# A change to a kernel

A Trainium2 kernel in Tile. Each change is traced through the code before it is run; then its result is given, and at the end why.

## The inputs

From the reference program:

~~~python
D_MODEL = 1024
BATCH = 1
SEQ = 256
DEPTH = 2
GRID_W = 64
CTX_LEN = 256
HEAD_DIM = 64
DIFF_HEADS = 4
DIFF_V_DIM = 2 * HEAD_DIM
WIN_Q_HEADS = 8
WIN_KV_HEADS = 2
WINDOW = 128
WIN_BLOCK = 128
Q_BLOCK = 128
ROPE_BASE = 10000.0
DIFF_QK_W = DIFF_HEADS * 2 * HEAD_DIM
DIFF_VW = DIFF_HEADS * DIFF_V_DIM
WIN_Q_W = WIN_Q_HEADS * HEAD_DIM
WIN_KV_W = WIN_KV_HEADS * HEAD_DIM
Q_W = DIFF_QK_W + WIN_Q_W
KV_W = DIFF_QK_W + DIFF_VW + 2 * WIN_KV_W
ATTN_PROJ_W = Q_W + KV_W
MIX_W = DIFF_VW + WIN_Q_W
HYENA_ORDER = 2
SHORT_CONV = 3
FILTER_EMB = 33
FILTER_HID = 64
FILTER_OUT_SCALE = 0.05
DECAY_TARGET = 1e-2
FAST_DECAY_PCT = 0.3
SLOW_DECAY_PCT = 1.5
N_EXPERTS = 16
N_GROUPS = 4
EXPERTS_PER_GROUP = N_EXPERTS // N_GROUPS
TOP_K = 2
EXPERT_FF = 1024
MOE_BLOCK = 128
LN_EPS = 1e-5
DEEPNORM_ALPHA = (2 * DEPTH) ** 0.25
DEEPNORM_BETA = (8 * DEPTH) ** -0.25
NEG_INF = -1e30
kernel_name = 'hybrid_diffattn_wingqa_hyena_groupmoe'
~~~

The reference program's inputs, by name, type and shape:

~~~text
x: float32 [1, 256, 1024]
c: float32 [1, 1024]
ctx: float32 [1, 256, 1024]
c_ctx: float32 [1024]
mod_w: float32 [2, 1024, 6144]
mod_b: float32 [2, 6144]
ln_g: float32 [2, 2, 1024]
ln_b: float32 [2, 2, 1024]
attn_w_in: float32 [1, 1024, 2304]
attn_lambda: float32 [1, 4, 64]
attn_subln_g: float32 [1, 128]
attn_sink: float32 [1, 8]
attn_w_out: float32 [1, 1024, 1024]
hy_w_in: float32 [1, 1024, 3072]
hy_conv_w: float32 [1, 3, 3072]
hy_conv_b: float32 [1, 3072]
hy_ffn_w_in: float32 [1, 33, 64]
hy_ffn_w_hid: float32 [1, 2, 64, 64]
hy_ffn_b: float32 [1, 3, 64]
hy_sin_freq: float32 [1, 3, 64]
hy_ffn_w_out: float32 [1, 64, 4096]
hy_skip: float32 [1, 2, 1024]
hy_w_out: float32 [1, 1024, 1024]
router_w: float32 [1024, 16]
router_bias: float32 [16]
exp_w_gate: float32 [2, 16, 1024, 1024]
exp_w_up: float32 [2, 16, 1024, 1024]
exp_w_down: float32 [2, 16, 1024, 1024]
~~~

## The kernel

This version passes the check below. Parts that the changes do not touch are left out, as marked.

~~~python
import math
from contextlib import ExitStack
import concourse.bass as bass
import concourse.tile as tile
from concourse import mybir
F32 = mybir.dt.float32
F32R = mybir.dt.float32r
BF16 = mybir.dt.bfloat16
I32 = mybir.dt.int32
AF = mybir.ActivationFunctionType
ALU = mybir.AluOpType
AX = mybir.AxisListType
ET = mybir.EngineType
PSUM = bass.MemoryType.PSUM
DRAM = bass.MemoryType.DRAM
N, D, NE, FF = 256, 1024, 16, 1024
KC = D // 128
ALPHA = 4 ** 0.25
EPS = 1e-5
LAM_INIT = 0.8 - 0.6 * math.exp(0.0)
NEG = -1e30
# ... lines 22 to 30 stand in the diff
MOD_DVE = {(1, 0), (2, 0), (2, 1), (3, 0)}
# ... lines 32 to 43 stand in the diff
IOTAS = [32, 64, 128]
MAGIC = 12582912.0
C_HI = 6.28125
C_LO = 2 * math.pi - 6.28125
PI_F = 3.1415925
OI = 0
# ... lines 50 to 57 left out
def emit(tc, I, O):
# ... lines 59 to 61 left out
    with es:
        cp = es.enter_context(tc.tile_pool(name="cp", bufs=1))
# ... lines 64 to 66 left out
        dram = es.enter_context(tc.tile_pool(name="dram", bufs=1, space=DRAM))
# ... lines 68 to 75 left out
        def mbank(i=None):
# ... lines 77 to 79 left out
            return miscp.tile([128, 512], F32, name=f"mis{i}", tag=f"mis{i}")
        slots = {"turn": RING - 1, "more": 0}
        def wtile(i=None):
            if i is None:
                slots["turn"] = (slots["turn"] + 1) % (RING + slots["more"])
                i = slots["turn"] - RING
            if i < 0:
                return ring.tile([128, 2048], F32, name="w", tag="w")
            return slots["pool"].tile([128, 2048], F32, name=f"w{i}", tag=f"w{i}")
# ... lines 89 to 101 stand in the diff
            n = 1
            for s in shape:
                n *= s
            v = t[:, :n]
            if len(shape) == 2:
                v = v.rearrange("p (a b) -> p a b", a=shape[0])
            if cond is None:
                sp.dma_start(out=v, in_=src)
            else:
                sp.dma_start(out=v, in_=src, cond=cond)
            return v
        def r_(ap):
            return ap.bitcast(F32R)
        def split(v, hi, lo, eng=None):
            act.activation(r_(hi), v, AF.Copy)
            (eng or dve).tensor_tensor(out=r_(lo), in0=v, in1=hi, op=ALU.subtract)
        flip = [0]
        def evac(out, in_, eng=None):
            if eng is None:
                flip[0] ^= 1
                eng = "a" if flip[0] else "v"
            if eng == "a":
                act.activation(out, in_, AF.Copy)
            else:
                dve.tensor_copy(out, in_)
        blob = cp.tile([128, BKEEP], F32, name="blob")
        ident = blob[:, OI:OI + 128]
# ... lines 129 to 137 left out
        xs = cp.tile([128, 2, D], F32, name="xs")
# ... lines 139 to 153 left out
        def setup(ip):
# ... lines 155 to 198 left out
            lp = ip.tile([128, 2, 64], F32, name="lp")
# ... lines 200 to 206 left out
        mdram = dram.tile([2, 4, 8, 128], F32, name="mdram")
# ... lines 208 to 235 left out
        sums = {}
        def mod_fin(l, s, bank):
# ... lines 238 to 246 left out
            if s == 2:
                g2 = mcol(l, 5)
# ... lines 249 to 260 left out
        def mod_first():
            for h in range(2):
                bank = abank()
                for i in range(4):
# ... lines 265 to 268 left out
                    for k in range(2):
                        for v in range(2):
                            j = 2 * k + v
                            pe.matmul(bank[32 * j:32 * j + 32, :], cz[:, 2 * i + k, :], w[:, k, v], start=(i == 0), stop=(i == 3),
                                      tile_position=(0, 32 * j))
# ... lines 274 to 304 left out
        def ln_core(r, xn, e=0, halves=1):
            mv, rs = ln_stats(r, e)
            w_ = D // halves
            for h in range(halves):
                s_ = slice(w_ * h, w_ * h + w_)
                dve.tensor_scalar(out=xn[:, s_], in0=r[:, s_], scalar1=mv[:, 0:1], scalar2=rs, op0=ALU.subtract, op1=ALU.mult)
        def transpose_affine(dstT, xn, sc, sh, t, bank=mbank):
# ... lines 312 to 329 left out
        def out_weights(src):
            return [load(src[256 * i:256 * i + 256, :].rearrange("(k p) n -> p k n", p=128), [2, 1024]) for i in range(4)]
        def stage_h2():
            return hp.tile([128, 2, D], F32, name="h2", tag="h2")
        def mixer_tail(l, stage, mixT, wout, R):
            g1b, G2, B2 = (mod_bc(stage, l, v, nm, sp) for v, nm in enumerate(("g1b", "G2", "B2")))
# ... lines 336 to 342 stand in the diff
            dve.memset(rws, 0.0)
            dve.tensor_tensor(out=rws[:, :, 0:16], in0=rw, in1=ca[:, :, None].to_broadcast([128, KC, NE]), op=ALU.mult)
            lcol = stage.tile([128, 1], F32, name="lcol", tag="lcol")
            dve.memset(lcol, 0.0)
            for kc in range(KC):
                pe.matmul(lg[0:16, 256:257], rw[:, kc, :], cb[:, kc:kc + 1], start=(kc == 0), stop=(kc == KC - 1))
            dve.tensor_copy(lcol[0:16, :], lg[0:16, 256:257])
            def project(t, banks, kh):
                for kc, hf in kh:
# ... lines 352 to 354 left out
            def normalize(t, banks):
                r = rr_[t]
                for hf in range(2):
                    s_ = slice(512 * hf, 512 * hf + 512)
# ... lines 359 to 361 left out
                ln_core(r, xs[:, t, :], halves=2)
            def logits(t, engs):
                for c0 in range(0, KC, 4):
                    tb = mbank()
                    for dc in range(c0, c0 + 4):
                        pe.transpose(tb[:, 128 * (dc - c0):128 * (dc - c0) + 128], xs[:, t, 128 * dc:128 * dc + 128], ident)
                    evac(xnT[:, c0:c0 + 4, 128 * t:128 * t + 128], tb.rearrange("p (a b) -> p a b", a=4), engs[c0 // 4])
                for c0 in range(0, KC, 4):
# ... lines 370 to 376 stand in the diff
                pool.tensor_tensor(out=h2[:, t, :], in0=xs[:, t, :], in1=G2, op=ALU.mult)
                return pool.tensor_tensor(out=h2[:, t, :], in0=h2[:, t, :], in1=B2, op=ALU.add).ins
            rr_ = [stage.tile([128, D], F32, name=f"lnr{t}", tag=f"lnr{t}") for t in range(2)]
            lng, lnb = (row_bc(stage, I[nm][l, 0:1, :], nm, sp) for nm in ("ln_g", "ln_b"))
            prj = [[abank(), abank()] for _ in range(2)]
            project(0, prj[0], [(kc, hf) for kc in range(KC) for hf in range(2)])
            normalize(0, prj[0])
            h2_ops(0)
            m = project(1, prj[1], [(kc, hf) for hf in range(2) for kc in range(KC)])
# ... lines 386 to 393 left out
            with tc.issue_after(last):
                for t in range(2):
                    pool.tensor_tensor(out=xs[:, t, :], in0=xs[:, t, :], in1=lng, op=ALU.mult)
                    pool.tensor_tensor(out=xs[:, t, :], in0=xs[:, t, :], in1=lnb, op=ALU.add)
            def T(name, shape):
                return stage.tile(shape, F32, name=name, tag=name, bufs=1)
            mx = T("r_mx", [128, 2])
            dve.tensor_reduce(out=mx, in_=lg[:, 0:32].rearrange("p (t e) -> p t e", t=2), axis=AX.X, op=ALU.max, negate=True)
            e_ = rp.tile([128, 2, 16], F32, name="r_e", tag="r_e", bufs=1)
# ... lines 403 to 408 stand in the diff
            for t in range(2):
                dve.scalar_tensor_tensor(out=se[:, t, :], in0=e_[:, t, :], scalar=rsum[:, t:t + 1], in1=rb, op0=ALU.mult, op1=ALU.add)
            s4 = se.rearrange("p t (g a b) -> p t g a b", g=4, a=2)
            hi, ps = T("r_hi", [128, 2, 4, 2]), T("r_ps", [128, 2, 4, 2])
            hh, pm = T("r_hh", [128, 2, 4]), T("r_pm", [128, 2, 4])
            dve.tensor_tensor(out=hi, in0=s4[:, :, :, :, 0], in1=s4[:, :, :, :, 1], op=ALU.max)
            dve.tensor_tensor(out=ps, in0=s4[:, :, :, :, 0], in1=s4[:, :, :, :, 1], op=ALU.add)
            dve.tensor_tensor(out=hh, in0=hi[:, :, :, 0], in1=hi[:, :, :, 1], op=ALU.add)
# ... lines 417 to 447 left out
            ws = rp.tile([128, 2], F32, name="r_ws", tag="r_ws", bufs=1)
# ... lines 449 to 455 left out
                dve.tensor_tensor(out=R["wt"], in0=sc, in1=ws[:, :, None].to_broadcast([128, 2, 16]), op=ALU.mult)
            def permute(mp):
# ... lines 458 to 463 left out
                dve.tensor_scalar(out=R["ints"][:, 0], in0=ki, scalar1=4, scalar2=511, op0=ALU.arith_shift_right, op1=ALU.bitwise_and)
                dve.tensor_scalar(out=R["ints"][:, 1], in0=ki, scalar1=15, scalar2=15, op0=ALU.bitwise_and, op1=ALU.bitwise_xor)
# ... lines 466 to 468 left out
                num = mp.tile([128, 16], F32, name="s_num", tag="s_num", bufs=1)
                dve.tensor_copy(num, R["ints"][:, 1])
                dve.tensor_tensor(out=Q, in0=num[:, :, None].to_broadcast([128, 16, 16]), in1=i16[:, None, :].to_broadcast([128, 16, 16]),
                                  op=ALU.is_equal)
                for nm in ("rank", "wt"):
                    dve.tensor_tensor(out=big, in0=R[nm][:, :, None, :].to_broadcast([128, 2, 16, 16]),
                                      in1=Q[:, None].to_broadcast([128, 2, 16, 16]), op=ALU.mult)
# ... lines 476 to 485 stand in the diff
                ts.append(load(src(nm, i), [2, 1024], cond, len(ts) if new else None))
                if len(ts) == most:
                    break
            return ts
        def hots(mp, tb_, base, S, between=None):
# ... lines 491 to 497 stand in the diff
                dve.tensor_scalar(out=rb_, in0=rank[:, :, 0], scalar1=-float(base), scalar2=None, op0=ALU.add)
                rk = [rb_[:, t:t + 1] for t in range(2)]
            for t in range(2):
                dve.tensor_scalar(out=Pu[:, t, :], in0=io[:, 0:S], scalar1=rk[t], scalar2=None, op0=ALU.is_equal)
            if between:
                between()
            for t in range(2):
                dve.tensor_scalar(out=Pw[:, t, :], in0=io, scalar1=rk[t], scalar2=wt[:, t],
                                  op0=ALU.is_equal, op1=ALU.mult)
            return Pu, Pw
# ... lines 508 to 519 stand in the diff
                G = 128 // S
                nn = D // G
                gb = turn_mis(E)
                for t in range(2):
                    for j in range(G):
                        pe.matmul(gb[S * j:S * j + S, 0:nn], Pu[:, t, :], E["h2"][:, t, nn * j:nn * j + nn],
                                  start=(t == 0), stop=(t == 1), tile_position=(0, S * j))
                evac(xg[:, 0:nn], gb[:, 0:nn], "v")
                tb = turn_mis(E)
                nb = nn // 128
                for b in range(nb):
                    pe.transpose(tb[:, 128 * b:128 * b + 128], xg[:, 128 * b:128 * b + 128], ident)
                evac(xeT.rearrange("p (j b) s -> p b j s", b=nb), tb[:, 0:nn].rearrange("p (b j s) -> p b j s", b=nb, s=S), "v")
            else:
                for c0 in range(0, KC, 4):
                    gb = turn_mis(E)
                    for dc in range(c0, c0 + 4):
# ... lines 537 to 543 stand in the diff
            evac(PT, tb[:, 0:N], "v")
# ... lines 545 to 612 stand in the diff
                fl = dict(start=(kc == 0), stop=(kc == KC - 1))
                for (base, S) in sw:
                    xeT = xe_of(E, base, S)
                    G = 128 // S
                    nn = 1024 // G
                    for m in range(2):
                        w = E["w"][2 * i + m][:, k, :]
                        if S == 128:
                            for hf in range(2):
                                pe.matmul(A[base][2 * m + hf], xeT[:, kc, :], w[:, 512 * hf:512 * hf + 512], **fl)
                        else:
                            for j in range(G):
                                pe.matmul(A[base][m][S * j:S * j + S, 0:nn], xeT[:, kc, :], w[:, nn * j:nn * j + nn],
                                          tile_position=(0, S * j), **fl)
# ... lines 627 to 651 stand in the diff
                touch_silu()
            sw, bank = CL[cls], E["bank"] + E["mis"]
            A = {base: bank[4 * bi:4 * bi + (4 if S == 128 else 2)] for bi, (base, S) in enumerate(sw)}
            i0, i1 = 4 * part // parts, 4 * (part + 1) // parts
# ... lines 656 to 733 stand in the diff
                    return (R["rank"][:, :, 0:1], R["wt"][:, :, 0:1]) if p == 0 else (R["rankP"][:, :, rnk(p):rnk(p) + 1], R["wtP"][:, :, rnk(p):rnk(p) + 1])
                def branch(n, cls, run, sure=False):
                    if cls == [32] and not sure:
                        with tc.If(n > 0):
                            run(32)
                    elif len(cls) == 1:
                        run(cls[0])
                    else:
                        k = 2 if len(cls) > 3 else 1
                        with tc.If(n <= cls[k - 1]) as a:
                            branch(n, cls[:k], run, sure)
# ... lines 745 to 764 stand in the diff
                    xg[p] = mp.tile([128, 256], F32, name="xge", tag="xge", bufs=1), mp.tile([128, 2, 128], F32, name="Pwe", tag="Pwe", bufs=1)
                    gb = turn_mis(E)
                    for t in range(2):
                        dve.tensor_scalar(out=Pu[:, t, :], in0=iot[32][:, 0:32], scalar1=rank[:, t], scalar2=None, op0=ALU.is_equal)
                        for j in range(4):
                            pe.matmul(gb[32 * j:32 * j + 32, 0:256], Pu[:, t, :], h2[:, t, 256 * j:256 * j + 256],
                                      start=(t == 0), stop=(t == 1), tile_position=(0, 32 * j))
                    for t in range(2):
                        dve.tensor_scalar(out=xg[p][1][:, t, :], in0=iot[32], scalar1=rank[:, t], scalar2=wt[:, t], op0=ALU.is_equal, op1=ALU.mult)
                    evac(xg[p][0], gb[:, 0:256], "v")
                def gather_b(p, E, eng="v"):
                    nxt[p] = mp.tile([128, 1024], F32, name="xe0", tag="xe0", bufs=1)
                    tb = turn_mis(E)
                    for b in range(2):
                        pe.transpose(tb[:, 128 * b:128 * b + 128], xg[p][0][:, 128 * b:128 * b + 128], ident)
                    evac(nxt[p][:, 0:256].rearrange("p (j b s) -> p b j s", b=2, s=32), tb[:, 0:256].rearrange("p (b j s) -> p b j s", b=2, s=32), eng)
                def gather_c(p, E):
# ... lines 782 to 797 stand in the diff
                    if p == 0:
# ... lines 799 to 822 stand in the diff
                            gather_b(p + 1, E)
# ... lines 824 to 842 stand in the diff
                        gather_b(p + 1, E)
# ... lines 844 to 850 stand in the diff
                if l == 0:
                    for t in range(2):
                        ln_core(xs[:, t, :], xs[:, t, :], 1)
        hp = es.enter_context(tc.tile_pool(name="hp", bufs=1))
        def hm(shape, nm):
            return hp.tile(shape, F32, name=nm, tag="h2")
        rp = es.enter_context(tc.tile_pool(name="rp", bufs=1))
        def routing_tables():
            r = {nm: rp.tile([128, 2, 16], F32, name=nm, tag=nm, bufs=2) for nm in ("rank", "wt", "rankP", "wtP")}
            r["sort"] = rp.tile([128, 3, 16], F32, name="sort", tag="sort")
            r["ints"] = rp.tile([128, 3, 16], I32, name="ints", tag="ints", bufs=2)
            return r
        R = routing_tables()
        mixT = hm([128, KC, N], "mixT")
        with tc.tile_pool(name="s0", bufs=1) as s0:
            hT = s0.tile([128, KC, 512], F32, name="hT0")
# ... lines 867 to 907 left out
            def proj(c0, width, toks, fin):
                st = {}
                def piece(t):
# ... lines 911 to 915 left out
                    bank = abank()
# ... lines 917 to 968 left out
                sums = sm.tile([128, 2], F32, name="sums")
# ... lines 970 to 993 left out
                sums = sm.tile([128, 2], F32, name="sums")
# ... lines 995 to 1081 left out
            for hh in range(2):
                tb = mbank()
                for h in range(2 * hh, 2 * hh + 2):
                    for qc in range(2):
                        c0 = 256 * (h - 2 * hh) + 128 * qc
# ... lines 1087 to 1090 left out
        if True:
            wo = out_weights(I["attn_w_out"][0])
            rmore = more_ring(0)
            with tc.tile_pool(name="s0b", bufs=1, reuse_waits="tile") as s0b:
                h2, first = mixer_tail(0, s0b, mixT, wo, R)
# ... lines 1096 to 1098 left out
        def filt_mlp():
# ... lines 1100 to 1113 left out
            hid = zT
            kdim = 33
            for a in range(3):
# ... lines 1117 to 1129 left out
                hid, kdim = h, 64
# ... lines 1131 to 1135 left out
        def spec_loads(o, q):
            c0 = FQ * q
# ... lines 1138 to 1147 left out
        def filt_spec(o, q):
            hs, FF = fl_state["hs"], fl_state["FF"]
            c0 = FQ * q
# ... lines 1151 to 1167 left out
        def filler(p):
            if p == 0:
                filt_mlp()
                spec_loads(*oq[0])
            for i in [i for i, p_ in enumerate(FILL) if p_ == p]:
                filt_spec(*oq[i])
                if i + 1 < len(oq):
                    spec_loads(*oq[i + 1])
        def win_tile(s, i, slot=None):
            return load(wi[512 * i:512 * i + 512, 512 * s:512 * s + 512].rearrange("(k p) n -> p k n", p=128), [4, 512], slot=slot)
        with tc.tile_pool(name="fp", bufs=1, reuse_waits="tile", side="right") as fp:
            wi = I["hy_w_in"][0]
# ... lines 1180 to 1186 stand in the diff
        if True:
            hTh = hm([128, KC, N], "hTh")
            with tc.tile_pool(name="s1a", bufs=1) as sa:
                x1T = sa.tile([128, 2, D], F32, name="x1T")
                vT = sa.tile([128, 2, D], F32, name="vT")
                scr = {nm: sa.tile([128, 2, 512], F32, name=nm) for nm in ("ed", "su", "ms", "md")}
                hT = sa.tile([128, KC, N], F32, name="hT1", tag="hT1")
                hTl = sa.tile([128, KC, N], F32, name="hTl", tag="x2c")
                wsp = {}
                def win_loads(s):
                    ws = [win_tile(s, i) if s or i >= NAHEAD else ws0[i] for i in range(2)]
# ... lines 1198 to 1211 left out
                gb = sa.tile([128, 2, D], F32, name="gb", tag="Y", bufs=2)
# ... lines 1213 to 1222 left out
                def win(s):
                    for cc in range(4):
                        ch = 4 * s + cc
                        b = abank()
                        for kc in range(KC):
                            w = [w_[:, kc % 4, 128 * cc:128 * cc + 128] for w_ in wsp[s][kc // 4]]
                            low = (hTl if s < 4 else x2_[1])[:, kc, :]
# ... lines 1230 to 1247 left out
                def fwd(src, sp_, s):
                    s_ = slice(512 * s, 512 * s + 512)
# ... lines 1250 to 1266 left out
                    Y = sa.tile([128, 2, 2, 512], F32, name="Y", tag="Y", bufs=2)
# ... lines 1268 to 1270 left out
                def inv1(Y, s):
                    s_ = slice(512 * s, 512 * s + 512)
# ... lines 1273 to 1314 left out
            with tc.tile_pool(name="s1b", bufs=1, reuse_waits="tile") as s1b:
# ... lines 1316 to 1357 left out
    iw = np.concatenate([g(a).T / 256 for a in eo for g in (np.cos, lambda a: -np.sin(a))], 1)
# ... lines 1359 to 1376 left out
    arrays, I = {}, {}
# ... lines 1378 to 1381 left out
        I[name] = nc.dram_tensor(f"in_{name}", a.shape, mybir.dt.from_np(a.dtype), kind="ExternalInput").ap()
# ... lines 1383 to 1387 left out
~~~

## The check

Each version is built for the chip and then run in the instruction-level simulator with its race detector on. The run must end, and the outputs must be finite and agree with the reference within bounds. A version can fail by a data race, a semaphore race, a deadlock, NaN or inf, wrong values, a read of memory that it has not written, or a refusal by the build. The simulator fills memory that was never written with NaN and refuses most reads of bytes that still belong to an earlier tile. Tile gives a tile its slot at its first write; tiles of one tag take their slots in the order in which the code first writes them, while other ready work may be reordered; a deadlock over slots is found when the kernel is built.

## Change 1, to the kernel above

~~~diff
--- before.py
+++ after.py
@@ -22,9 +22,12 @@
 BIG = 1e30
 PAD = -3e38
 RING = 12
-MORE = [4, 6]
-ORDER = [4, 1, 6, 3, 5, 10, 0, 8, 2, 9, 7, 11, 12, 13]
-FILL = [3, 4, 5, 6, 7, 9, 10, 12]
+MORE = [3, 5]
+DENSE = 2
+ORDER = [2, 3, 4, 5, 6, 7, 8, 9, 10, 11, 12, 13]
+NPOS = 2 + len(ORDER)
+PIECES = {1 + i: (i // 4, i // 2 % 2, i % 2) for i in range(4 * DENSE)}
+FILL = [7, 8, 9, 10, 10, 11, 11, 12]
 MODS = (12, 34)
 MLAG = 2
 RLAG = 3
@@ -32,12 +35,9 @@
 PARTS = {0: 4, 1: 2}
 PARTSD = {0: 2, 1: 2}
 FIRST = 4
-MANY = 3
-WIDE = [128, 256]
-RARE = [p for p in range(2, 16) if ORDER[p - 2] > 9]
-AHEAD = [15, 15]
+RARE = [p for p in range(2, NPOS) if ORDER[p - 2] > 9]
+AHEAD = [NPOS - 1, NPOS - 1]
 NAHEAD = 1
-TURN = 11
 WPOOL = [[]] * 6
 WSPLIT = [1, 2, 3, 4, 5]
 FQ = 256
@@ -89,13 +89,16 @@
         def more_ring(l):
             pool_ = tc.tile_pool(name=f"ring{l}", bufs=1, reuse_waits="tile")
             slots["pool"] = pool_.__enter__()
-            return pool_
+            xp = tc.tile_pool(name=f"xp{l}", bufs=1, reuse_waits="tile")
+            slots["xp"] = xp.__enter__()
+            return xp, pool_
         def all_slots(n):
             slots["more"] = n
             slots["turn"] = RING + n - 1
         def less_ring(pool_):
             all_slots(0)
-            pool_.__exit__(None, None, None)
+            for p_ in pool_:
+                p_.__exit__(None, None, None)
         def load(src, shape, cond=None, slot=None):
             t = wtile(slot)
             v = t
@@ -336,7 +339,7 @@
             early = expert_loads(l, 0, most=MORE[l], new=True)
             all_slots(MORE[l])
             ca, cb = fold[:, l, 0], fold[:, l, 1]
-            xnT = stage.tile([128, KC, N], F32, name="xnT", tag="hT")
+            xnT = slots["xp"].tile([128, KC, N], F32, name="xnT", tag="xnT")
             h2 = stage_h2()
             lg = abank()
             rws = stage.tile([128, KC, 32], F32, name="rws", tag="rws")
@@ -370,7 +373,7 @@
                     for j in range(4):
                         pe.matmul(lg[32 * j:32 * j + 32, 128 * t:128 * t + 128], rws[:, c0 + j, :], xnT[:, c0 + j, 128 * t:128 * t + 128],
                                   start=(c0 == 0), stop=(c0 > 0), tile_position=(0, 32 * j))
-                lp = xnT[:, 0, 128 * t:128 * t + 128]
+                lp = stage.tile([128, 128], F32, name="lp", tag="lp", bufs=2)
                 dve.tensor_scalar(out=lp, in0=lg[:, 128 * t:128 * t + 128], scalar1=lcol, scalar2=None, op0=ALU.add)
                 pe.matmul(lg[:, 272 + 16 * t:288 + 16 * t], lp, gsum, start=True, stop=True)
             def h2_ops(t):
@@ -403,6 +406,9 @@
             ssum = T("r_s", [128, 2])
             for t in range(2):
                 act.activation(e_[:, t, :], lg[:, 16 * t:16 * t + 16], AF.Exp, bias=mx[:, t:t + 1], accum_out=ssum[:, t:t + 1])
+            for kc in range(KC):
+                act.activation(xnT[:, kc, :], xnT[:, kc, :], AF.Identity, bias=cb[:, kc:kc + 1], scale=ca[:, kc:kc + 1])
+            R["h2T"] = xnT
             rsum = rp.tile([128, 2], F32, name="r_rs", tag="r_rs", bufs=1)
             dve.reciprocal(rsum, ssum)
             se = T("r_se", [128, 2, 16])
@@ -476,10 +482,11 @@
                     dve.tensor_reduce(out=R[nm + "P"], in_=big, axis=AX.X, op=ALU.add)
             R["permute"], R["weights"] = permute, weights
             return h2, first
+        def expert_of(l, nm, idx):
+            return I[nm][l, idx] if isinstance(idx, int) else I[nm][l, bass.ds(idx, 1)].rearrange("o k f -> (o k) f")
         def expert_loads(l, idx, cond=None, have=(), most=12, new=False):
             def src(nm, i):
-                a = I[nm][l, idx] if isinstance(idx, int) else I[nm][l, bass.ds(idx, 1)].rearrange("o k f -> (o k) f")
-                return a[256 * i:256 * i + 256, :].rearrange("(k p) f -> p k f", p=128)
+                return expert_of(l, nm, idx)[256 * i:256 * i + 256, :].rearrange("(k p) f -> p k f", p=128)
             order = [(nm, i) for i in range(4) for nm in ("exp_w_gate", "exp_w_up")] + [("exp_w_down", i) for i in range(4)]
             ts = list(have)
             for nm, i in order[len(ts):]:
@@ -491,7 +498,7 @@
             rank, wt = tb_
             io = iot[S]
             Pu = mp.tile([128, 2, S], F32, name="Pu", tag="Pu", bufs=1)
-            Pw = mp.tile([128, 2, 128], F32, name="Pw", tag="Pw")
+            Pw = mp.tile([128, 2, 128], F32, name="Pw", tag="Pw", bufs=1)
             rk = [rank[:, t] for t in range(2)]
             if base:
                 rb_ = sm.tile([128, 2], F32, name="rb_")
@@ -508,12 +515,7 @@
         def turn_mis(E):
             E["turn"] ^= 1
             return E["mis"][E["turn"]]
-        def put(out, low, in_):
-            if low is None:
-                evac(out, in_, "v")
-            else:
-                split(in_, out, low)
-        def gather(hot, S, E, PT, xeT, low=None):
+        def gather(hot, S, E, PT, xeT):
             Pu, Pw = hot
             if S < 128:
                 xg = spare(E)
@@ -537,7 +539,7 @@
                         for t in range(2):
                             pe.matmul(gb[:, (dc - c0) * S:(dc - c0 + 1) * S], E["h2"][:, t, 128 * dc:128 * dc + 128], Pu[:, t, :],
                                       start=(t == 0), stop=(t == 1))
-                    put(xeT[:, c0:c0 + 4, :], None if low is None else low[:, c0:c0 + 4, :], gb.rearrange("p (a b) -> p a b", a=4))
+                    evac(xeT[:, c0:c0 + 4, :], gb.rearrange("p (a b) -> p a b", a=4), "v")
             tb = turn_mis(E)
             for t in range(2):
                 pe.transpose(tb[:, 128 * t:128 * t + 128], Pw[:, t, :], ident)
@@ -545,68 +547,17 @@
         def touch_silu():
             act.activation(dumm, epsc[:, 0:1], AF.Silu)
         def xe_of(E, base, S):
-            c0 = 0 if base == 0 else 1024 + 512 * (base // 64 - 2)
-            return E["xe"][c0 // 1024][:, c0 % 1024:c0 % 1024 + KC * S].rearrange("p (k s) -> p k s", s=S)
+            if E["all"]:
+                return E["h2T"][:, :, base:base + S]
+            return E["xe"][:, 0:KC * S].rearrange("p (k s) -> p k s", s=S)
         def spare(E):
             return E["aTs"][:, 0:4].rearrange("p a b -> p (a b)")
         def expert_gather(mp, E, cls):
-            if cls == 256:
-                for t in range(2):
-                    xeT, low = E["x"][128 * t] if "x" in E else (xe_of(E, 128 * t, 128), None)
-                    for c0 in range(0, KC, 4):
-                        tb = turn_mis(E)
-                        for dc in range(c0, c0 + 4):
-                            pe.transpose(tb[:, 128 * (dc - c0):128 * (dc - c0) + 128], E["h2"][:, t, 128 * dc:128 * dc + 128], ident)
-                        put(xeT[:, c0:c0 + 4, :], None if low is None else low[:, c0:c0 + 4, :], tb.rearrange("p (a b) -> p a b", a=4))
-                return
-            for bi, (base, S) in enumerate(CL[cls]):
+            E["all"] = cls == 256
+            if not E["all"]:
+                S = cls
                 if not (E["early"] and S == 32):
-                    xeT, low = E["x"][base] if "x" in E else (xe_of(E, base, S), None)
-                    gather(hots(mp, E["tab"], base, S), S, E, E["PTs"][:, bi, :], xeT, low)
-        def flat(t):
-            return t.rearrange("p a b -> p (a b)")
-        def products(E, w, outs, start, stop):
-            wd = E["to"][0][0].shape[1]
-            for c in range(0, 512, wd):
-                hi, lo = E["to"][E["part"] % len(E["to"])]
-                E["part"] += 1
-                split(w[:, c:c + wd], hi, lo)
-                for out, a in outs:
-                    for i, (x, y) in enumerate(((a[0], hi), (a[1], hi), (a[0], lo))):
-                        pe.matmul(out[:, c:c + wd], r_(x), r_(y), start=start and i == c == 0, stop=stop and i == 2 and c + wd == 512)
-        def arena_of(mp):
-            T = lambda tag: mp.tile([128, 2048 if tag == "aTs" else 1024], F32, name=tag, tag=tag, bufs=1)
-            return T("aTs"), [T("xe0"), T("xe1")]
-        def operands(arena, cls):
-            h, x = arena
-            if cls == 128:
-                return [(h[:, 0:1024], h[:, 1024:2048])], x
-            return [(h[:, 0:1024], x[0]), (h[:, 1024:2048], x[1])], []
-        def pieces(T, E, cls, more):
-            b = [T("buf0"), T("buf1")]
-            wd = 512 if cls == 128 else 256
-            E["part"] = 0
-            E["to"] = [(t[:, c:c + wd], t[:, c + wd:c + 2 * wd]) for t in more + b for c in range(0, 1024, 2 * wd)]
-        def many_first(mp, E, cls):
-            blocks, bank = CL[cls], E["bank"] + E["mis"]
-            A = {base: bank[4 * bi:4 * bi + (4 if S == 128 else 2)] for bi, (base, S) in enumerate(blocks)}
-            def T(tag, shape=[128, 1024]):
-                return mp.tile(shape, F32, name=tag, tag=tag, bufs=1)
-            if cls not in WIDE:
-                E["aTs"], E["xe"] = T("aTs", [128, 16, 128]), [T("xe0"), T("xe1")]
-                expert_gather(mp, E, cls)
-                expert_up(E, blocks, A, 0, 4)
-                return
-            ops, more = operands(arena_of(mp), cls)
-            E["x"] = {base: [a.rearrange("p (k s) -> p k s", s=S) for a in o] for (base, S), o in zip(blocks, ops)}
-            expert_gather(mp, E, cls)
-            pieces(T, E, cls, more)
-            for kc in range(KC):
-                for m in range(2):
-                    for hf in range(2):
-                        products(E, E["w"][2 * (kc // 2) + m][:, kc % 2, 512 * hf:512 * hf + 512],
-                                 [(A[base][2 * m + hf], [x[:, kc, :] for x in E["x"][base]]) for base, _ in blocks], kc == 0, kc == KC - 1)
-            del E["x"]
+                    gather(hots(mp, E["tab"], 0, S), S, E, E["PT"], xe_of(E, 0, S))
         def expert_up(E, sw, A, i0, i1):
             for kc in range(2 * i0, 2 * i1):
                 i, k = kc // 2, kc % 2
@@ -627,25 +578,25 @@
         def halves_of(E, base, S):
             n = 8 * S
             wd = min(n, 512)
-            to = E["hid"][base // 128] if "hid" in E else [E["aTs"][:, base // 16:] if "aTs" in E else None, None]
-            return [[E["buf"][base // 128][:, q * wd:q * wd + wd]] + [t if t is None else t[:, q * wd // 128:(q * wd + wd) // 128, :] for t in to] + [wd]
-                    for q in range(n // wd)]
+            aT = E["aTs"][:, base // 16:]
+            return [(E["buf"][base // 128][:, q * wd:q * wd + wd], aT[:, q * wd // 128:(q * wd + wd) // 128, :], wd) for q in range(n // wd)]
         def expert_act(E, sw, A):
             for (base, S) in sw:
                 prs = [(A[base][0], A[base][1])] if S < 128 else [(A[base][0], A[base][2]), (A[base][1], A[base][3])]
-                for (ac, _, _, wd), (g, u) in zip(halves_of(E, base, S), prs):
+                for (ac, _, wd), (g, u) in zip(halves_of(E, base, S), prs):
                     act.activation(ac, g[:, 0:wd], AF.Silu)
                     dve.tensor_tensor(out=ac, in0=ac, in1=u[:, 0:wd], op=ALU.mult)
         def expert_turn(E, sw):
             i = 0
             for (base, S) in sw:
-                for ac, aT, low, wd in halves_of(E, base, S):
+                for ac, aT, wd in halves_of(E, base, S):
                     tb = E["bank"][i]
                     i += 1
                     for b in range(wd // 128):
                         pe.transpose(tb[:, 128 * b:128 * b + 128], ac[:, 128 * b:128 * b + 128], ident)
-                    put(aT, low, tb[:, 0:wd].rearrange("p (a b) -> p a b", b=128))
+                    evac(aT, tb[:, 0:wd].rearrange("p (a b) -> p a b", b=128), "v")
         def expert_first(mp, E, cls, part, parts):
+            E["all"] = cls == 256
             if part == 0:
                 expert_gather(mp, E, cls)
             if part == parts - 1:
@@ -656,78 +607,106 @@
             expert_up(E, sw, A, i0, i1)
             if i1 == 4:
                 expert_act(E, sw, A)
-        def many_down(mp, E, cls, g2b):
-            def T(tag, shape=[128, 1024]):
-                return mp.tile(shape, F32, name=tag, tag=tag, bufs=1)
+        def expert_down(E, cls, g2, k0, k1):
             blocks, bank = CL[cls], E["bank"] + E["mis"]
-            touch_silu()
-            A = {base: bank[4 * bi:4 * bi + (4 if S == 128 else 2)] for bi, (base, S) in enumerate(blocks)}
-            E["buf"] = [T("buf0"), T("buf1")]
-            expert_act(E, blocks, A)
-            if cls in WIDE:
-                ops, more = operands(arena_of(mp), cls)
-                E["hid"] = [[a.rearrange("p (a b) -> p a b", b=128) for a in o] for o in ops]
+            if k0 == 0:
                 expert_turn(E, blocks)
-                pieces(T, E, cls, more)
-            else:
-                E["aTs"] = T("aTs", [128, 16, 128])
-            expert_down(E, cls, g2b, 0, KC)
-        def expert_down(E, cls, g2b, k0, k1):
-            blocks, bank = CL[cls], E["bank"] + E["mis"]
-            wide = "hid" in E
-            if k0 == 0 and not wide:
-                expert_turn(E, blocks)
-            ys = {128: [4], 192: [0, 2], 256: [2, 6]}.get(cls, [2])
-            Y = {b[0]: bank[y0:y0 + 2] for y0, b in zip(ys, blocks)}
-            for c in range(2 * k0, 2 * k1):
-                kc, hf = c // 4 * 2 + c % 2, c // 2 % 2
-                w = E["w"][8 + kc // 2][:, kc % 2, 512 * hf:512 * hf + 512]
-                if wide:
-                    products(E, w, [(Y[base][hf], [a[:, kc, :] for a in E["hid"][bi]]) for bi, (base, _) in enumerate(blocks)], kc == 0, kc == KC - 1)
-                    continue
+            Y = {b[0]: bank[y0:y0 + 2] for y0, b in zip({128: [4], 256: [2, 6]}.get(cls, [2]), blocks)}
+            for kc in range(k0, k1):
+                w = E["w"][8 + kc // 2][:, kc % 2, :]
+                fl = dict(start=kc == 0, stop=kc == KC - 1)
                 for (base, S) in blocks:
                     aT = E["aTs"][:, base // 16:base // 16 + S // 16, :]
                     G = 128 // S
-                    q = (kc + hf * (G // 2)) % G
                     j, b = kc // (8 // G), kc % (8 // G)
-                    fl = dict(start=kc < G, stop=kc >= KC - G)
-                    if S < 128:
-                        fl["tile_position"] = (0, S * q)
-                    out = Y[base][hf][S * q:S * q + S, :]
-                    pe.matmul(out, aT[:, b, S * j:S * j + S], w, **fl)
-            if wide and k1 == KC:
-                E["buf"] = [E["mp"].tile([128, 1024], F32, name=f"buf{i}", tag=f"buf{i}", bufs=1) for i in range(2)]
-            E.pop("hid", None)
+                    lhs = aT[:, b, S * j:S * j + S]
+                    if S == 128:
+                        for hf in range(2):
+                            pe.matmul(Y[base][hf], lhs, w[:, 512 * hf:512 * hf + 512], **fl)
+                    else:
+                        nn = D // G
+                        for q in range(G):
+                            pe.matmul(Y[base][0][S * q:S * q + S, 0:nn], lhs, w[:, nn * q:nn * q + nn], tile_position=(0, S * q), **fl)
             if k1 < KC:
                 return
-            def scaled(hf):
-                s_ = slice(512 * hf, 512 * hf + 512)
-                for bi, (base, S) in enumerate(blocks):
-                    dve.tensor_tensor(out=E["buf"][bi][:, s_], in0=Y[base][hf], in1=g2b[:, s_], op=ALU.mult)
+            g2b, g2r = g2
             if cls == 256:
                 for hf in range(2):
-                    scaled(hf)
+                    s_ = slice(512 * hf, 512 * hf + 512)
+                    for bi, (base, S) in enumerate(blocks):
+                        dve.tensor_tensor(out=E["buf"][bi][:, s_], in0=Y[base][hf], in1=g2b[:, s_], op=ALU.mult)
                 for t in range(2):
                     dve.scalar_tensor_tensor(out=xs[:, t, :], in0=E["buf"][t], scalar=E["tab"][1][:, t], in1=xs[:, t, :],
                                              op0=ALU.mult, op1=ALU.add)
                 return
-            o0 = {128: [0, 1, 2, 3], 192: [4, 5, 0, 1]}.get(cls, [4, 5, 2, 3])
-            for hf in range(2):
-                s_ = slice(512 * hf, 512 * hf + 512)
-                scaled(hf)
+            S, buf, y = cls, E["buf"][0], Y[0]
+            ob = [bank[i] for i in ([0, 1, 2, 3] if S == 128 else [4, 5, 3, 1])]
+            if S == 128:
+                for hf in range(2):
+                    s_ = slice(512 * hf, 512 * hf + 512)
+                    dve.tensor_tensor(out=buf[:, s_], in0=y[hf], in1=g2b[:, s_], op=ALU.mult)
+                    for t in range(2):
+                        pe.matmul(ob[2 * t + hf], E["PT"][:, 128 * t:128 * t + 128], buf[:, s_], start=True, stop=True)
+            else:
+                G = 128 // S
+                nn = D // G
+                if S == 32:
+                    dve.tensor_tensor(out=buf[:, 0:nn], in0=y[0][:, 0:nn], in1=g2r, op=ALU.mult)
+                else:
+                    for q in range(G):
+                        r = slice(S * q, S * q + S)
+                        dve.tensor_tensor(out=buf[r, 0:nn], in0=y[0][r, 0:nn], in1=g2b[r, nn * q:nn * q + nn], op=ALU.mult)
                 for t in range(2):
-                    ob = bank[o0[2 * hf + t]]
-                    for bi in range(len(blocks)):
-                        pe.matmul(ob, E["PTs"][:, bi, 128 * t:128 * t + 128], E["buf"][bi][:, s_], start=(bi == 0), stop=(bi == len(blocks) - 1))
+                    for q in range(G):
+                        r = slice(S * q, S * q + S)
+                        o = ob[q][:, nn * t:nn * t + nn] if S == 32 else ob[2 * t + q]
+                        pe.matmul(o, E["PT"][r, 128 * t:128 * t + 128], buf[r, 0:nn], start=True, stop=True, tile_position=(S * q, 0))
+                if S == 32:
+                    for q in range(G):
+                        x_ = xs[:, :, nn * q:nn * q + nn]
+                        dve.tensor_tensor(out=x_, in0=x_, in1=ob[q].rearrange("p (t n) -> p t n", t=2), op=ALU.add)
+                    return
+            for t in range(2):
+                for hf in range(2):
+                    s_ = slice(512 * hf, 512 * hf + 512)
+                    dve.tensor_tensor(out=xs[:, t, s_], in0=xs[:, t, s_], in1=ob[2 * t + hf], op=ALU.add)
+        def dense_loads(l, ix, half, down):
+            if down:
+                w = expert_of(l, "exp_w_down", ix)
+                return [load(w[512 * half + 256 * i:512 * half + 256 * i + 256, :].rearrange("(k p) f -> p k f", p=128), [2, 1024]) for i in range(2)]
+            ws = [expert_of(l, nm, ix) for nm in ("exp_w_gate", "exp_w_up")]
+            return [[load(w[512 * i:512 * i + 512, 512 * half:512 * half + 512].rearrange("(k p) f -> p k f", p=128), [4, 512]) for i in range(2)]
+                    for w in ws]
+        def dense_up(mp, E, ws, h2T):
+            hid = mp.tile([128, 4, N], F32, name="hid", tag="hid", bufs=1)
+            for fb in range(4):
+                b = E["bank"][4 + fb % 2]
+                for m in range(2):
+                    for kc in range(KC):
+                        pe.matmul(b[:, N * m:N * m + N], ws[m][kc // 4][:, kc % 4, 128 * fb:128 * fb + 128], h2T[:, kc, :],
+                                  start=(kc == 0), stop=(kc == KC - 1))
+                act.activation(hid[:, fb, :], b[:, 0:N], AF.Silu)
+                dve.tensor_tensor(out=hid[:, fb, :], in0=hid[:, fb, :], in1=b[:, N:2 * N], op=ALU.mult)
+            return hid
+        def dense_down(mp, E, ws, hid, wt, g2b):
             for hf in range(2):
                 s_ = slice(512 * hf, 512 * hf + 512)
                 for t in range(2):
-                    dve.tensor_tensor(out=xs[:, t, s_], in0=xs[:, t, s_], in1=bank[o0[2 * hf + t]], op=ALU.add)
-        CL = {32: [(0, 32)], 64: [(0, 64)], 128: [(0, 128)], 192: [(0, 128), (128, 64)], 256: [(0, 128), (128, 128)]}
+                    b = E["bank"][4 + t]
+                    for fb in range(4):
+                        pe.matmul(b, hid[:, fb, 128 * t:128 * t + 128], ws[fb // 2][:, fb % 2, s_], start=(fb == 0), stop=(fb == 3))
+                    o = E["aTs"][:, 4 * t:4 * t + 4].rearrange("p a b -> p (a b)")
+                    dve.scalar_tensor_tensor(out=o, in0=b, scalar=wt[:, t], in1=g2b[:, s_], op0=ALU.mult, op1=ALU.mult)
+                    dve.tensor_tensor(out=xs[:, t, s_], in0=xs[:, t, s_], in1=o, op=ALU.add)
+        CL = {32: [(0, 32)], 64: [(0, 64)], 128: [(0, 128)], 256: [(0, 128), (128, 128)]}
         ENG = [ET.PE, ET.Activation, ET.DVE, ET.Pool, ET.SP]
         def moe(l, h2, R, first, filler, ahead):
             with tc.tile_pool(name=f"mp{l}", bufs=2, reuse_waits="tile") as mp:
                 g2b = mod_bc(mp, l, 3, "g2b", pool)
+                g2r = mp.tile([128, 256], F32, name="g2r", tag="g2r", bufs=1)
+                for q in range(4):
+                    pool.dma_start(out=g2r[32 * q:32 * q + 32, :], in_=mdram[l, 3].rearrange("a b -> (a b)")[None, 256 * q:256 * q + 256].to_broadcast([32, 256]))
+                g2 = g2b, g2r
                 def rnk(p):
                     return p if p < 2 else ORDER[p - 2] + 2
                 def tables(p):
@@ -745,20 +724,15 @@
                         with a.Else():
                             branch(n, cls[k:], run, sure)
                 def expert(p):
-                    E = {"h2": h2, "tab": tables(p), "early": p == 0 or p in nxt}
-                    E["PTs"] = mp.tile([128, 2, N], F32, name="PTs", tag="PTs", bufs=1)
-                    E["mp"] = mp
+                    E = {"h2": h2, "h2T": R["h2T"], "tab": tables(p), "early": p == 0 or p in nxt, "all": False}
+                    E["PT"] = mp.tile([128, N], F32, name="PT", tag="PT", bufs=1)
                     E["bank"], E["mis"], E["turn"] = [abank(i) for i in range(6)], [mbank(i) for i in range(2)], 0
-                    if many(p):
-                        return E
                     E["aTs"] = mp.tile([128, 16, 128], F32, name="aTs", tag="aTs", bufs=1)
-                    E["xe"] = [nxt.pop(p) if p in nxt else mp.tile([128, 1024], F32, name="xe0", tag="xe0", bufs=1)]
+                    E["xe"] = nxt.pop(p) if p in nxt else mp.tile([128, 1024], F32, name="xe0", tag="xe0", bufs=1)
                     return E
                 nxt, xg = {}, {}
-                def many(p):
-                    return 1 < p < NE and ORDER[p - 2] < MANY
                 def ahead_of(p):
-                    return p == 1 or 1 < p < NE and FIRST <= ORDER[p - 2] <= 9
+                    return p == 1 or 1 < p < NPOS and FIRST <= ORDER[p - 2] <= 9
                 def gather_a(p, E):
                     rank, wt = tables(p)
                     Pu = mp.tile([128, 2, 32], F32, name="Pue", tag="Pue", bufs=1)
@@ -782,16 +756,16 @@
                     tb = turn_mis(E)
                     for t in range(2):
                         pe.transpose(tb[:, 128 * t:128 * t + 128], xg[p][1][:, t, :], ident)
-                    evac(E["PTs"][:, 0, :], tb[:, 0:N], "v")
+                    evac(E["PT"], tb[:, 0:N], "v")
                 def rest(E):
-                    E["xe"].append(mp.tile([128, 1024], F32, name="xe1", tag="xe1", bufs=1))
                     E["buf"] = [mp.tile([128, 1024], F32, name=f"buf{i}", tag=f"buf{i}", bufs=1) for i in range(2)]
                 E = expert(0)
                 hot = hots(mp, E["tab"], 0, 32, R["weights"])
-                gather(hot, 32, E, E["PTs"][:, 0, :], xe_of(E, 0, 32))
+                gather(hot, 32, E, E["PT"], xe_of(E, 0, 32))
                 R["permute"](mp)
                 second = expert_loads(l, 1, most=MORE[l])
-                for p in range(NE):
+                hid = {}
+                for p in range(NPOS):
                     if p == AHEAD[l]:
                         ahead()
                     n = nc.values_load(R["ints"][0:1, 0, rnk(p):rnk(p) + 1], engines=ENG, min_val=0, max_val=256)
@@ -799,24 +773,25 @@
                         ts = first
                     else:
                         ix = nc.values_load(R["ints"][0:1, 1, rnk(p):rnk(p) + 1], engines=[ET.SP], min_val=0, max_val=NE - 1)
-                        lead = 1 < p < NE and ORDER[p - 2] == 0
-                        ts = expert_loads(l, ix, cond=None if lead else (n > 0), have=second if p == 1 else ())
+                        ts = expert_loads(l, ix, cond=n > 0, have=second if p == 1 else (), most=8)
+                        if p in PIECES:
+                            r, half, down = PIECES[p]
+                            iw = nc.values_load(R["ints"][0:1, 1, 2 + r:3 + r], engines=[ET.SP], min_val=0, max_val=NE - 1)
+                            dw = dense_loads(l, iw, half, down)
+                        ts = expert_loads(l, ix, cond=n > 0, have=ts)
                         E = expert(p)
                     E["w"] = ts
-                    if not many(p):
-                        rest(E)
+                    rest(E)
                     if p and E["early"]:
                         gather_c(p, E)
                     if p and ahead_of(p + 1):
                         gather_a(p + 1, E)
                     most = 256 if p < 2 else min(256, 2 * N // (ORDER[p - 2] + 1))
                     cls = [c for c in CL if c < most] + [min(c for c in CL if c >= most)]
-                    if many(p):
-                        cls = [c for c in cls if c not in (192, 256)] + [256] * (cls[-1] > 128)
                     if p in RARE:
                         def whole(c_):
                             expert_first(mp, E, c_, 0, 1)
-                            expert_down(E, c_, g2b, 0, KC)
+                            expert_down(E, c_, g2, 0, KC)
                         with tc.If(n > 0):
                             branch(n, cls, whole, sure=True)
                         if ahead_of(p + 1):
@@ -824,19 +799,14 @@
                         if filler:
                             filler(p)
                         continue
-                    if many(p):
-                        if lead:
-                            cls = [c_ for c_ in cls if c_ in WIDE]
-                        branch(n, cls, lambda c_: many_first(mp, E, c_), sure=lead)
-                        branch(n, cls, lambda c_: many_down(mp, E, c_, g2b), sure=lead)
-                        if ahead_of(p + 1):
-                            gather_b(p + 1, E, "a")
-                        if filler:
-                            filler(p)
-                        continue
                     parts = PARTS.get(p, 1)
                     for part in range(parts):
                         branch(n, cls, lambda c_: expert_first(mp, E, c_, part, parts))
+                    if p in PIECES:
+                        if down:
+                            dense_down(mp, E, dw, hid[r], R["wtP"][:, :, 2 + r:3 + r], g2b)
+                        else:
+                            hid[r] = dense_up(mp, E, dw, R["h2T"])
                     if ahead_of(p + 1):
                         if p == 0:
                             gather_a(1, E)
@@ -844,7 +814,7 @@
                     d_ = PARTSD.get(p, 1)
                     ds = [(KC * i // d_, KC * (i + 1) // d_) for i in range(d_)]
                     for k0, k1 in ds:
-                        branch(n, cls, lambda c_: expert_down(E, c_, g2b, k0, k1))
+                        branch(n, cls, lambda c_: expert_down(E, c_, g2, k0, k1))
                     if filler:
                         filler(p)
                 act.activation(dumm, epsc[:, 0:1], AF.Sqrt)
@@ -1180,7 +1150,6 @@
             ws0 = []
             def ahead():
                 ws0.extend(win_tile(0, i, -1) for i in range(NAHEAD))
-                slots["turn"] = TURN
             moe(0, h2, R, first, filler, ahead)
         less_ring(rmore)
         R = routing_tables()
~~~

### Trace

1. The diff, hunk by hunk.
- Constants: `MORE` 3/5, `DENSE`, 12-entry `ORDER`, `NPOS` = 14, `PIECES` for p=1..8, new `FILL`, `AHEAD` = 13; `TURN`, `MANY`, `WIDE` go.
- `more_ring`/`less_ring`: second pool `xp{l}`.
- `mixer_tail`: `xnT` in `xp`, `lp` its own tile, `xnT` turned into `h2T` in place.
- `expert_of` split out; `Pw` bufs=1; `put` and low parts go.
- `xe_of`/`expert_gather`: class 256 reads `h2T`. Many-path removed.
- `expert_down`: new column-tile and row-tile layout, banks 2 and [4,5,3,1], `g2r`.
- `dense_*`: `hid`, banks 4 and 5, `aTs` scratch.
- `moe`: new loads, `PT`, single `xe`; the `slots["turn"] = TURN` line goes.

2. Coverage of experts. `rnk(p)` is `ORDER[p-2]+2`, so p=2..13 takes table columns 4..15. Columns 0 and 1 are p=0, 1. Columns 2 and 3 are `2 + r`, r=0,1, in `PIECES`. i=0 gives (0,0,0), i=1 (0,0,1), i=3 (0,1,1), i=7 (1,1,1): both halves, up before down. All 16 are covered once. For p=2, `most` is 512//3=170, giving 32, 64, 128, 256; for p=3 it is 128. Every class has its `CL` key.

3. Is `h2T` the right data? The logits use `rw*ca` against `xnT` plus `rw`·`cb`, hence h2 = xnT·ca+cb per feature, exactly `AF.Identity, bias=cb[:, kc:kc+1], scale=ca[:, kc:kc+1]`. [128,1] pointers are legal for ScalarE. The old `lp` overwrote `xnT[:, 0]`; it now has its own two-buffer tile, so chunk 0 survives. The activations follow the logits matmuls in code, and the tracked write-after-read orders them. The `xp` pool stays open until `less_ring`, after `moe`, and closes before its ring pool.

4. Ring slots, l=0: 12 ring + 3 extra = 15. An "up" position loads 8+4+4 = 16 tiles. Could the 16th deadlock? It needs the slot of a gate tile, which `expert_first` frees; that block reads only loads 1..8, and at p=1..8 it is a separate `If` from `expert_down`. The load can therefore be scheduled after that block. No cycle.

5. RARE positions place first and down in one `If`, so all 12 loads must have slots before it. At p=13 the win tile also holds a ring slot, and the reset to `TURN` is gone. Count: `all_slots(3)` sets turn 14. Taking `first` as the remaining 9 of 12 tiles (its line is left out) and no ring loads in the unseen filler, experts p=1..12 add 144 and dense pieces 4·4+4·2=24. Turn = (14+9+144+24) mod 15 = 191 mod 15 = 11. The next loads take extras 12, 13, 14, then ring turns 0..8: 9 ring tiles plus one win tile, 10 of 12. The removed constant was also 11, so the value is reproduced by the count itself.

6. `have` chaining: at p=1, `second` has 3 (or 5) tiles, `most=8` stops at 8, then `order[8:]` runs to 12. Indices `2*i+m` and `8+kc//2` match. Dense tiles are [4,512] and [2,1024], 2048 words each.

7. `expert_down`, S=32: G=4, nn=256. At kc=0, j=0, b=0; kc=3: j=1, b=1; kc=7: j=3, b=1, matching hidden column 256j+128b in the transposed tile. Each q accumulates kc 0..7 into partitions 32q..32q+31 of bank 2. Could the four starts erase one another? The Trainium skill's PSUM page gives the zero region as the bank times the quadrants written; these quadrants differ, and for S=64 they are pairs. The halves (0,4) and (4,8) at p=0,1 keep the same bank with no writer between.

8. Combination. For S=32 `buf[:, 0:256]` times `g2r` row block q, loaded with `256*q:256*q+256`; all 128 partitions are written. `PT[r]` must hold the same hot rows in every quadrant. The old combination contracted all 128 partitions of partial sums through the same table, so the rows are already repeated per S. Matmuls use `tile_position=(S*q, 0)`. The PSUM page warns that different row tiles must not write one bank together. S=32 gives q its own `ob[q]`: banks 4, 5, 3, 1. S=64 uses `ob[2*t+q]`, four distinct banks. At t=1 the same row tile returns to its bank at other columns; the cleared bits do not touch finished data. S=128 writes banks 0..3 while Y sits in 4, 5.

9. Transposes precede Y: class 256 uses banks 0..3, and Y begins in 2 and 6 after tracked evacuations. All eight A banks were read by `expert_act` in the last part, before `dense_up` takes 4 and 5.

10. `dense_up`: fb=0 bank 4, fb=1 bank 5, fb=3 bank 5. m=0 fills columns 0..255 and completes; m=1's start clears bits, not data. ScalarE then VectorE read the bank, ordered through `hid`. `dense_down`: PSUM `b`, SBUF `g2b`, one PSUM input, legal for VectorE. Scratch `aTs[:, 0:8]` is free: gather's use is over and `expert_turn` rewrites it later. Weights from `wtP` are produced by `permute` before the loop; the class-256 path already multiplies every token by that table, so unrouted tokens carry zero.

11. Single-buffer tags: `hid` written at p=1, read at p=2, rewritten at p=3; `xe0` of p+1 in `gather_b` follows the last read by `expert_first`; `Pw` is written and transposed in each branch that gathers. In `xe_of`, `E["all"]` is set per branch before use, and initial gathers see False.

12. Space in `mp`: old `PTs` 2K, `Pw` 2K, `xe1` 4K = 8K; new `PT` 1K, `Pw` 1K, `g2r` 1K, `hid` 4K = 7K. One extra 8K slot is traded for `xnT` 8K. The stage gains 1K for `lp` and loses the `xnT` request; its total cannot be formed. `FILL` still has 8 positions below 14, and `ahead_of(14)` is false.

13. No followed suspicion ends in a fault. The riskiest access is the row-tiled combination, closed by `ob[q]`/`ob[2 * t + q]`; next is the slot count at p=13, closed by turn 11. What remains is stage space and unseen ring users. The forecast is a pass.

Verdict before the run: it passes the check (chance of passing: 77 in 100).

### Result

The version passed the check. It also gave the right result on a Trainium2 chip.

## Why change 1 passed

A near version failed with a data race:

~~~text
PsumBankConflict: PSUM bank conflict (core 0): PE WRITE(acc4_1837) and the earlier PE WRITE(acc4_1837) both use PSUM bank 4, partitions 0-31, and nothing orders them: the earlier instruction is PE instruction #769 and engine PE is only synchronized with PE instructions through #768. PSUM collision: two Tensor Engine matmuls from different row tiles (stationary operands at SBUF partitions 0 and 32, tiling mode 32x128) write the same PSUM bank quadrant (partitions 0-127 and 0-127) without ordering. The PE array runs different row tiles of one tiling mode concurrently; on trn2 this is NRT error 1004 (PSUM_COLLISION) at 4 or more fp32 columns per matmul and silently wrong sums at 1-2 columns.
[cut]
~~~

From that version to this one:

~~~diff
--- before.py
+++ after.py
@@ -657,9 +657,14 @@
                         r = slice(S * q, S * q + S)
                         dve.tensor_tensor(out=buf[r, 0:nn], in0=y[0][r, 0:nn], in1=g2b[r, nn * q:nn * q + nn], op=ALU.mult)
-                for t, q in ([(0, 0), (0, 2), (1, 1), (1, 3), (0, 1), (0, 3), (1, 0), (1, 2)] if S == 32 else [(0, 0), (0, 1), (1, 0), (1, 1)]):
-                    r = slice(S * q, S * q + S)
-                    c0 = nn * q
-                    pe.matmul(ob[2 * t + c0 // 512][:, c0 % 512:c0 % 512 + nn], E["PT"][r, 128 * t:128 * t + 128], buf[r, 0:nn],
-                              start=True, stop=True, tile_position=(S * q, 0))
+                for t in range(2):
+                    for q in range(G):
+                        r = slice(S * q, S * q + S)
+                        o = ob[q][:, nn * t:nn * t + nn] if S == 32 else ob[2 * t + q]
+                        pe.matmul(o, E["PT"][r, 128 * t:128 * t + 128], buf[r, 0:nn], start=True, stop=True, tile_position=(S * q, 0))
+                if S == 32:
+                    for q in range(G):
+                        x_ = xs[:, :, nn * q:nn * q + nn]
+                        dve.tensor_tensor(out=x_, in0=x_, in1=ob[q].rearrange("p (t n) -> p t n", t=2), op=ALU.add)
+                    return
             for t in range(2):
                 for hf in range(2):
~~~

The likeliest break was the S=32 combination, where four stationary slices `E["PT"][r, ...]` start at SBUF partitions 0, 32, 64 and 96. Different row tiles of one tiling mode may run concurrently, so no two may write one PSUM bank quadrant unordered. The PSUM skill page and the message both state this rule.

The line that keeps it is `o = ob[q][:, nn * t:nn * t + nn] if S == 32 else ob[2 * t + q]`. With S=32 each q has its own bank of 4, 5, 3, 1, and both t values of a bank come from the same row tile. With S=64 the four (t, q) pairs take four banks.

The near version chose `ob[2 * t + c0 // 512]` with `c0 = nn * q` and nn=256. Then (0,0) and (0,1) both write bank 4, from row tiles 0 and 32; three matmuls to other banks stand between them but order nothing. The message names acc4, partitions 0 and 32 and tiling mode 32x128, which fits this pair; that it is this pair is likely, since source lines are not named. Because a bank now holds one quarter of the columns for both token tiles, the new add reads `ob[q].rearrange("p (t n) -> p t n", t=2)` into the matching `xs` columns.

The trace in hindsight. The forecast was right. Step 8 decided it: it found the row-tile rule and closed it with banks 4, 5, 3, 1 and `ob[2*t+q]`. Recounted: step 5, 14+9+144+24 = 191, and 191 mod 15 = 11; step 4, 8+4+4 = 16; step 12, 8K against 7K.

Step 5 rested on the unprinted `first` line and on a filler without ring loads; step 8's repeated table rows were inferred from the old combination; step 12 left the stage total open. The passing run settles the outcome for this kernel, though not the count of 11 itself: the build found space, no slot deadlock arose, and the outputs agreed. The chip run gave the right result too.

To carry over. When a matmul is split into row tiles by `tile_position=(S*q, 0)`, list the PSUM bank of every (t, q) and check that no bank receives unordered writes from two different row tiles, even at disjoint columns or with other matmuls between.
